# A change to a kernel

A Trainium2 kernel in Tile. Each change is traced through the code before it is run; then its result is given, and at the end why.

## The inputs

From the reference program:

~~~python
D_MODEL = 2048
BATCH = 1
SEQ = 256
DEPTH = 1
HEAD_DIM = 128
N_HEADS_DSA = 8
N_HEADS_MOBA = 8
KV_LATENT = 256
IDX_HEADS = 16
IDX_DIM = 64
DSA_TOPK_MAX = 256
MOBA_BLOCK = 256
MOBA_TOPK_MAX = 3
N_MEM = 256
N_HEADS_MEM = 4
D_FF = -(-8 * D_MODEL // (3 * 256)) * 256
ATTN_Q_BLOCK = 128
MOBA_Q_BLOCK = 64
DSA_WIDTH = N_HEADS_DSA * HEAD_DIM
MOBA_WIDTH = N_HEADS_MOBA * HEAD_DIM
MEM_WIDTH = N_HEADS_MEM * HEAD_DIM
SPLIT_SIZES = (DSA_WIDTH, KV_LATENT, IDX_HEADS * IDX_DIM, IDX_DIM, IDX_HEADS,
               MOBA_WIDTH, MOBA_WIDTH, MOBA_WIDTH, D_MODEL, D_MODEL)
IN_WIDTH = sum(SPLIT_SIZES)
ALPHA = (2.0 * DEPTH) ** 0.25
BETA = (8.0 * DEPTH) ** -0.25
LN_EPS = 1e-5
kernel_name = 'hybrid_dsa_moba_gated_deepnorm'
_drawn_inputs = setup_inputs
def setup_inputs(seed: int = 0) -> dict:
    key = jax.random.key(seed)
    ks = jax.random.split(key, 20)
    f32 = jnp.float32
    def nrm(k, shape, scale):
        return jax.random.normal(k, shape, f32) * scale
    v_off = sum(SPLIT_SIZES[:7])
    col_scale = jnp.ones((IN_WIDTH,), f32).at[v_off:v_off + MOBA_WIDTH].set(BETA)
    kv_scale = jnp.ones((2 * MEM_WIDTH,), f32).at[MEM_WIDTH:].set(BETA)
    return {
        'x': nrm(ks[0], (BATCH, SEQ, D_MODEL), 1.0),
        'mem': nrm(ks[1], (BATCH, N_MEM, D_MODEL), 1.0),
        'w_in': nrm(ks[2], (DEPTH, D_MODEL, IN_WIDTH), D_MODEL ** -0.5) * col_scale,
        'b_gate': nrm(ks[3], (DEPTH, 2, D_MODEL), 0.02),
        'kv_norm_g': 1.0 + nrm(ks[4], (DEPTH, KV_LATENT), 0.02),
        'idx_k_norm_g': 1.0 + nrm(ks[5], (DEPTH, IDX_DIM), 0.02),
        'idx_k_norm_b': nrm(ks[6], (DEPTH, IDX_DIM), 0.02),
        'w_uk': nrm(ks[7], (DEPTH, N_HEADS_DSA, HEAD_DIM, KV_LATENT), HEAD_DIM ** -0.5),
        'w_uv': nrm(ks[8], (DEPTH, N_HEADS_DSA, KV_LATENT, HEAD_DIM), BETA * KV_LATENT ** -0.5),
        'w_o_dsa': nrm(ks[9], (DEPTH, DSA_WIDTH, D_MODEL), BETA * DSA_WIDTH ** -0.5),
        'w_o_moba': nrm(ks[10], (DEPTH, MOBA_WIDTH, D_MODEL), BETA * MOBA_WIDTH ** -0.5),
        'w_out': nrm(ks[11], (DEPTH, D_MODEL, D_MODEL), BETA * D_MODEL ** -0.5),
        'w_q_mem': nrm(ks[12], (DEPTH, D_MODEL, MEM_WIDTH), D_MODEL ** -0.5),
        'w_kv_mem': nrm(ks[13], (DEPTH, D_MODEL, 2 * MEM_WIDTH), D_MODEL ** -0.5) * kv_scale,
        'w_o_mem': nrm(ks[14], (DEPTH, MEM_WIDTH, D_MODEL), BETA * MEM_WIDTH ** -0.5),
        'w_ffn_in': nrm(ks[15], (DEPTH, D_MODEL, 2 * D_FF), BETA * D_MODEL ** -0.5),
        'w_ffn_out': nrm(ks[16], (DEPTH, D_FF, D_MODEL), BETA * D_FF ** -0.5),
        'ln_g': 1.0 + nrm(ks[17], (DEPTH, 3, D_MODEL), 0.02),
        'ln_b': nrm(ks[18], (DEPTH, 3, D_MODEL), 0.02),
    }
def setup_inputs(seed=0):
    import zlib
    import numpy as np
    out = dict(_drawn_inputs(seed))
    spreads = {}
    factors = {'b_gate': 8.0, 'kv_norm_g': 8.0, 'idx_k_norm_g': 8.0, 'idx_k_norm_b': 8.0}
    for name, (base, spread) in spreads.items():
        noise = np.random.default_rng([zlib.crc32(name.encode()), seed]).standard_normal(out[name].shape)
        drawn = base * np.exp(spread * noise) if base else spread * noise
        out[name] = __import__('jax').numpy.asarray(drawn.astype(out[name].dtype))
    for name, factor in factors.items():
        out[name] = (out[name] * factor).astype(out[name].dtype)
    return out
~~~

## The kernel

This version passes the check below.

~~~python
from contextlib import ExitStack, nullcontext
import numpy as np
import concourse.bass as bass
import concourse.tile as tile
from concourse import mybir
from concourse._compat import with_exitstack
from concourse.masks import make_identity
F32 = mybir.dt.float32
F32R = mybir.dt.float32r
AF = mybir.ActivationFunctionType
ALU = mybir.AluOpType
AX = mybir.AxisListType
P = 128
S = 256
NT = S // P
D = 2048
ND = D // P
HD = 128
NH = 8
LAT = 256
IH = 16
IDIM = 64
TOPK = min(256, S // 4)
NMH = 4
DFF = 5632
C_QD, C_KV, C_QI = 0, 1024, 1280
C_KI, C_QM, C_KM, C_VM = 2304, 2384, 3408, 4432
C_GA, C_GB = 5456, 7504
ALPHA = float(2.0 ** 0.25)
EPS = 1e-5
SCALE = float(HD ** -0.5)
BIG = 1e30
TAKEN = -3e38
KC = 2
NTURN = 2
W = 512
class Side:
    def __init__(self):
        self.queue = []
    def add(self, gen):
        self.queue.append(gen)
    def step(self, n=1):
        while n > 0 and self.queue:
            try:
                next(self.queue[0])
                n -= 1
            except StopIteration:
                self.queue.pop(0)
    def finish(self):
        while self.queue:
            self.step(1)
@with_exitstack
def trunk(ctx: ExitStack, tc: tile.TileContext, a, out: bass.AP):
    nc = tc.nc
    const = ctx.enter_context(tc.tile_pool(name="const", bufs=1))
    big = ctx.enter_context(tc.tile_pool(name="big", bufs=14))
    stream = ctx.enter_context(tc.tile_pool(name="stream", bufs=3))
    work = ctx.enter_context(tc.tile_pool(name="work", bufs=2))
    acc = ctx.enter_context(tc.tile_pool(name="acc", bufs=4, space=bass.MemoryType.PSUM))
    aux = ctx.enter_context(tc.tile_pool(name="aux", bufs=4, space=bass.MemoryType.PSUM))
    dram = ctx.enter_context(tc.tile_pool(name="dram", bufs=6, space=bass.MemoryType.DRAM))
    side = Side()
    last = [None]
    lows = []
    later = []
    def flush():
        for g in list(later):
            try:
                next(g)
            except StopIteration:
                later.remove(g)
    count = [0]
    def nm(s):
        count[0] += 1
        return f"{s}_{count[0]}"
    def b8(dtype=F32R):
        return big.tile([P, D], dtype, tag="b8", name=nm("b8"))
    def ps_aux(dtype=F32):
        return aux.tile([P, W], dtype, tag="aux", name=nm("aux"))
    def ps_acc():
        return acc.tile([P, W], F32, tag="acc", name=nm("acc"))
    def stage(dtype=F32):
        return work.tile([P, W], dtype, tag="stage", name=nm("stage"), bufs=4)
    def f(ap):
        return ap.bitcast(F32)
    class Quad:
        def __init__(self, k=4, t=256):
            self.t = b8()
            self.mixed = False
            self.hi = self.t[:, :1024].rearrange("p (k t) -> p k t", k=k)
            self.lo = self.t[:, 1024:].rearrange("p (k t) -> p k t", k=k)
    def split(hi, lo, src, eng=None):
        nc.scalar.activation(hi, src, AF.Copy)
        return (eng or nc.vector).tensor_tensor(lo, src, f(hi), op=ALU.subtract)
    def behind():
        return tc.issue_after(lows[-1].ins) if lows else nullcontext()
    ident = const.tile([P, P], F32, name="ident")
    make_identity(nc, ident)
    identr = const.tile([P, P], F32R, name="identr")
    nc.vector.tensor_copy(identr, ident)
    mhalf = const.tile([P, 1], F32, name="mhalf")
    nc.gpsimd.memset(mhalf, -0.5)
    dist, dsel = [], []
    for tt in range(NT):
        k = P * (tt + 1)
        di = const.tile([P, k], F32, name=f"dist{tt}")
        nc.gpsimd.iota(di, pattern=[[-1, k]], base=tt * P, channel_multiplier=1,
                       allow_small_or_imprecise_dtypes=True)
        nc.gpsimd.affine_select(out=di, in_=di, pattern=[[-1, k]], compare_op=ALU.is_ge, fill=BIG,
                                base=tt * P, channel_multiplier=1)
        dist.append(di)
        dsel.append(const.tile([P, k], F32, name=f"dsel{tt}"))
    def row_of(src, n, name):
        t = const.tile([P, n], F32, name=name)
        nc.sync.dma_start(t, src.partition_broadcast(P))
        return t
    def bias_chunk(src):
        t = work.tile([P, W], F32, tag="bias", name=nm("bias"), bufs=3)
        nc.sync.dma_start(t, src.partition_broadcast(P))
        return t
    def rstd(dst, var, scale):
        nc.gpsimd.tensor_scalar(dst, var, scale, EPS, op0=ALU.mult, op1=ALU.add)
        nc.gpsimd.tensor_tensor(dst, dst, mhalf, op=ALU.pow)
    def to_quad(q, tt, src):
        p = ps_aux()
        for i in range(4):
            nc.tensor.transpose(p[:, i * P:(i + 1) * P], src[:, i * P:(i + 1) * P], ident)
        sl = slice(tt * P, (tt + 1) * P)
        pv = p.rearrange("p (k t) -> p k t", k=4)
        split(q.hi[:, :, sl], q.lo[:, :, sl], pv)
    def later_quad(q, tt, src):
        to_quad(q, tt, src)
        yield
    def turn(q, src, mixed=True):
        q.mixed = mixed
        yield from turned(q.hi, q.lo, src, mixed)
    def turned(hi, lo, src, mixed):
        n = src.shape[0]
        t = work.tile([P, S // 32, P], F32, tag="turn", name=nm("turn"), bufs=NTURN)[:, :n // 32]
        for i in range(4):
            nc.sync.dma_start(t[32 * i:32 * i + 32], src[:, i * P:(i + 1) * P].rearrange("(t i) c -> i t c", i=32))
        yield
        tr = work.tile([P, 4, S], F32, tag="tr", name=nm("tr"))[:, :, :n]
        v = t.rearrange("p t (j k) -> p k t j", k=4) if mixed else t.rearrange("p t (k j) -> p k t j", k=4)
        with behind():
            for i in range(4):
                nc.vector.transpose(tr[:, i, :], v[:, i])
        nc.scalar.activation(hi, tr, AF.Copy)
        yield
        nc.vector.tensor_tensor(lo, tr, f(hi), op=ALU.subtract)
    def spill():
        return dram.tile([S, W], F32, tag="spill", name=nm("spill"))
    def keep(d, tt, src):
        nc.sync.dma_start(d[tt * P:(tt + 1) * P, :], src)
    def chunk_in(pieces, c, n, held=False, mixed=False, fine=None, eng=None):
        raw = stream.tile([P, KC, W], F32, tag="raw", name=nm("raw"), bufs=5)
        at = 0
        for w in pieces:
            m = w.shape[1]
            if mixed:
                g = c * KC // 4
                rows = w[g * W:(g + 1) * W, :].rearrange("(p k) n -> p k n", k=4)[:, c * KC % 4:c * KC % 4 + KC, :]
            else:
                rows = w[c * KC * P:(c + 1) * KC * P, :].rearrange("(k p) n -> p k n", p=P)
            for k in ([slice(i, i + 1) for i in range(KC)] if fine else [slice(0, KC)]):
                last[0] = nc.sync.dma_start(raw[:, k, at:at + m], rows[:, k, :])
                if fine:
                    next(fine, None)
            at += m
        t = b8() if held else stream.tile([P, D], F32R, tag="hl", name=nm("hl"), bufs=4)
        hi, lo = [t[:, i * KC * W:(i + 1) * KC * W].rearrange("p (k n) -> p k n", k=KC) for i in range(2)]
        for k in ([slice(i, i + 1) for i in range(KC)] if fine else [slice(0, KC)]):
            ins = split(hi[:, k, :n], lo[:, k, :n], raw[:, k, :n], eng)
            if eng is None:
                lows.append(ins)
        return hi, lo
    def chunk_mm(o, act, tt, c, kts, n, w):
        hi, lo = w
        sl = slice(tt * P, (tt + 1) * P)
        for kk in range(KC):
            k = c * KC + kk
            q = act[k // 4]
            xh, xl = q.hi[:, k % 4, sl], q.lo[:, k % 4, sl]
            nc.tensor.matmul(o[:, :n], xh, hi[:, kk, :n], start=k == 0, stop=False)
            nc.tensor.matmul(o[:, :n], xh, lo[:, kk, :n], start=False, stop=False)
            nc.tensor.matmul(o[:, :n], xl, hi[:, kk, :n], start=False, stop=k == kts - 1)
    def product(act, pieces, steps=1, before=None, first=None, seq=0, stream_seq=0, done=None):
        n = sum(w.shape[1] for w in pieces)
        kts = pieces[0].shape[0] // P
        nchunk = kts // KC
        out = [ps_acc() for _ in range(NT)]
        for c in range(nchunk - seq):
            w = chunk_in(pieces, c, n, mixed=act[c * KC // 4].mixed, fine=first if c == 0 else None)
            if first is not None and c == 0:
                for _ in first:
                    pass
            if before is not None:
                before(c)
            for tt in range(NT):
                chunk_mm(out[tt], act, tt, c, kts, n, w)
            flush()
            side.step(steps)
        if seq:
            ws = []
            for i, c in enumerate(range(nchunk - seq, nchunk)):
                ws.append(chunk_in(pieces, c, n, held=i >= stream_seq, mixed=act[c * KC // 4].mixed))
                chunk_mm(out[0], act, 0, c, kts, n, ws[-1])
                side.step(steps)
            done(0, out[0])
            for i, c in enumerate(range(nchunk - seq, nchunk)):
                chunk_mm(out[1], act, 1, c, kts, n, ws[i])
                side.step(steps)
            done(1, out[1])
        elif done is not None:
            for tt in range(NT):
                done(tt, out[tt])
        return out
    def mm3(o, lh, ll, rh, rl, start, stop):
        nc.tensor.matmul(o, lh, rh, start=start, stop=False)
        nc.tensor.matmul(o, lh, rl, start=False, stop=False)
        nc.tensor.matmul(o, ll, rh, start=False, stop=stop)
    x, mem = a["x"][0], a["mem"][0]
    w_in = a["w_in"][0]
    xT = [Quad() for _ in range(4)]
    raw0 = stream.tile([P, NT, W], F32, tag="raw", name=nm("raw"), bufs=5)
    nc.sync.dma_start(raw0[:, 0, :], x[:P, :W])
    turns = {}
    def load_x(c, i):
        if c == 0 and i == 0:
            nc.sync.dma_start(raw0[:, 1, :], x[P:2 * P, :W])
            to_quad(xT[0], 0, raw0[:, 0, :])
        elif c == 0:
            to_quad(xT[0], 1, raw0[:, 1, :])
        if c in (1, 4, 7):
            j = (c + 2) // 3
            turns[j] = turn(xT[j], x[:, j * W:(j + 1) * W])
            next(turns[j])
        if c in (3, 6, 9):
            for _ in turns[c // 3]:
                pass
    ukT, uv = [], []
    def latent_weights():
        raw = b8(F32)
        rows = a["w_uk"][0].rearrange("h d c -> (h d) c")
        for i in range(4):
            nc.sync.dma_start(raw[32 * i:32 * i + 32].rearrange("p (t c) -> p t c", c=LAT // 4),
                              rows[:, i * LAT // 4:(i + 1) * LAT // 4].rearrange("(t i) c -> i t c", i=32))
        rawv = b8(F32)
        for cc in range(2):
            nc.sync.dma_start(rawv[:, cc * 1024:(cc + 1) * 1024].rearrange("p (h d) -> p h d", h=NH),
                              a["w_uv"][0].rearrange("h (c k) d -> k c h d", k=2)[cc])
        for _ in range(8):
            yield
        for cc in range(2):
            q = b8()
            tr = work.tile([P, 4, S], F32, tag="tr", name=nm("tr")).rearrange("p k t -> p (k t)")
            v = raw.rearrange("p (t j k) -> p k t j", k=2, j=32)[:, cc]
            with behind():
                for g in range(4):
                    nc.vector.transpose(tr[:, g * S:(g + 1) * S], v[:, g * 8:(g + 1) * 8])
            nc.scalar.activation(q[:, :1024], tr, AF.Copy)
            yield
            with behind():
                nc.vector.tensor_tensor(q[:, 1024:], tr, f(q[:, :1024]), op=ALU.subtract)
            ukT.append(q)
            yield
        for cc in range(2):
            q = b8()
            with behind():
                split(q[:, :1024], q[:, 1024:], rawv[:, cc * 1024:(cc + 1) * 1024])
            uv.append(q)
            yield
    def wide(wsrc, load, tail=2):
        out = [[ps_acc() for _ in range(NT)] for _ in range(2)]
        def mm(g, c, hi, lo):
            x_ = xT[c // 4]
            for tt in range(NT):
                sl = slice(tt * P, (tt + 1) * P)
                mm3(out[g][tt], x_.hi[:, c % 4, sl], x_.lo[:, c % 4, sl], hi[:, g * W:(g + 1) * W],
                    lo[:, g * W:(g + 1) * W], c == 0, c == ND - 1)
        held = []
        for c in range(ND):
            raw = stream.tile([P, 2 * W], F32, tag="raw", name=nm("raw"), bufs=5)
            t = stream.tile([P, D], F32R, tag="hl", name=nm("hl"), bufs=4)
            hi, lo = t[:, :2 * W], t[:, 2 * W:]
            parts = [slice(0, W), slice(W, 2 * W)] if c == 0 else [slice(0, 2 * W)]
            if c and c % 4 == 0:
                xT[c // 4].mixed = True
            for i, cs in enumerate(parts):
                rows = wsrc[c * P:(c + 1) * P, cs]
                if xT[c // 4].mixed:
                    rows = wsrc[c // 4 * W:(c // 4 + 1) * W, cs].rearrange("(p k) n -> p k n", k=4)[:, c % 4, :]
                last[0] = nc.sync.dma_start(raw[:, cs], rows)
                load(c, i)
            for cs in parts:
                lows.append(split(hi[:, cs], lo[:, cs], raw[:, cs]))
            if c < ND - tail:
                for g in range(2):
                    mm(g, c, hi, lo)
            else:
                held.append((c, hi, lo))
        for g in range(2):
            for h in held:
                mm(g, *h)
            yield out[g]
    qi = []
    for ps in wide(w_in[:, C_QI:C_KI], load_x):
        t = b8().rearrange("p (h t) -> p h t", h=8)
        for tt in range(NT):
            sl = slice(tt * P, (tt + 1) * P)
            qs = work.tile([P, 8, 2, IDIM], F32R, tag="tr", name=nm("tr"))
            pv = ps[tt].rearrange("p (h d) -> p h d", h=8)
            split(qs[:, :, 0, :], qs[:, :, 1, :], pv)
            for i in range(2):
                p = ps_aux(F32R)
                for j in range(4):
                    nc.tensor.transpose(p[:, j * P:(j + 1) * P],
                                        qs[:, i * 4 + j, :, :].rearrange("p a b -> p (a b)"), identr)
                pt = f(p).rearrange("p (h t) -> p h t", h=4)
                nc.scalar.activation(t[:, i * 4:i * 4 + 4, sl], pt, AF.Copy)
        qi.append(t)
    side.add(latent_weights())
    kvg = row_of(a["kv_norm_g"][0], LAT, "kvg")
    kig = row_of(a["idx_k_norm_g"][0], IDIM, "kig")
    kib = row_of(a["idx_k_norm_b"][0], IDIM, "kib")
    widx = const.tile([P, NT, IH], F32, name="widx")
    ckv = [stage()[:, :LAT] for _ in range(NT)]
    ckT = const.tile([P, 2, 2, S], F32R, name="ckT")
    kiA = const.tile([P, S], F32R, name="kiA")
    kiB = const.tile([P, S], F32R, name="kiB")
    ps = product(xT, [w_in[:, C_KV:C_QI], w_in[:, C_KI:C_QM]])
    for tt in range(NT):
        sl = slice(tt * P, (tt + 1) * P)
        p = ps[tt]
        junk = stage()
        ssq = work.tile([P, 1], F32, tag="ssq", name=nm("ssq"))
        nc.scalar.activation(junk[:, :LAT], p[:, :LAT], AF.Square, accum_out=ssq)
        r = work.tile([P, 1], F32, tag="rst", name=nm("rst"))
        rstd(r, ssq, 1.0 / LAT)
        nc.vector.scalar_tensor_tensor(ckv[tt], p[:, :LAT], r, kvg, op0=ALU.mult, op1=ALU.mult)
        st = work.tile([P, 6], F32, tag="st1", name=nm("st1"))
        mv = work.tile([P, 2], F32, tag="mv1", name=nm("mv1"))
        nc.vector.bn_stats(st, p[:, LAT:LAT + IDIM])
        nc.vector.bn_aggr(mv, st)
        r2 = work.tile([P, 1], F32, tag="rst2", name=nm("rst2"))
        rstd(r2, mv[:, 1:2], 1.0)
        kn = work.tile([P, IDIM], F32, tag="kn", name=nm("kn"))
        nc.vector.tensor_scalar(kn, p[:, LAT:LAT + IDIM], mv[:, 0:1], r2, op0=ALU.subtract, op1=ALU.mult)
        nc.vector.tensor_tensor(kn, kn, kig, op=ALU.mult)
        nc.vector.tensor_tensor(kn, kn, kib, op=ALU.add)
        nc.scalar.activation(widx[:, tt, :], p[:, LAT + IDIM:LAT + IDIM + IH], AF.Copy, scale=float(IH ** -0.5))
        ks = work.tile([P, 2, 2, IDIM], F32R, tag="ks", name=nm("ks"), bufs=1)
        nc.vector.tensor_copy(ks[:, 0, 0, :], kn)
        nc.vector.tensor_tensor(ks[:, 0, 1, :], kn, f(ks[:, 0, 0, :]), op=ALU.subtract)
        nc.vector.tensor_copy(ks[:, 1, 1, :], f(ks[:, 0, 0, :]))
        nc.vector.tensor_copy(ks[:, 1, 0, :], f(ks[:, 0, 1, :]))
        pk = ps_aux(F32R)
        for i in range(2):
            nc.tensor.transpose(pk[:, i * P:(i + 1) * P], ks[:, i, :, :].rearrange("p a b -> p (a b)"), identr)
        nc.vector.tensor_copy(kiA[:, sl], f(pk[:, 0:P]))
        nc.vector.tensor_copy(kiB[:, sl], f(pk[:, P:2 * P]))
        pc = ps_aux()
        for cc in range(2):
            nc.tensor.transpose(pc[:, cc * P:(cc + 1) * P], ckv[tt].rearrange("p (c k) -> p k c", k=2)[:, cc], ident)
        split(ckT[:, 0, :, sl], ckT[:, 1, :, sl], pc[:, :2 * P].rearrange("p (c t) -> p c t", c=2))
    khT, vh = [], []
    def latent_heads():
        for g in range(2):
            q = Quad()
            for i in range(2):
                p = ps_aux()
                for j in range(2):
                    h = g * 4 + i * 2 + j
                    for cc in range(2):
                        w = ukT[cc]
                        mm3(p[:, j * S:(j + 1) * S], w[:, h * P:(h + 1) * P], w[:, 1024 + h * P:1024 + (h + 1) * P],
                            ckT[:, 0, cc, :], ckT[:, 1, cc, :], cc == 0, cc == 1)
                pv = p.rearrange("p (k t) -> p k t", k=2)
                split(q.hi[:, 2 * i:2 * i + 2, :], q.lo[:, 2 * i:2 * i + 2, :], pv)
                yield
            khT.append(q)
        for g in range(2):
            q = Quad(k=2)
            for kt in range(NT):
                sl = slice(kt * P, (kt + 1) * P)
                p = ps_aux()
                for cc in range(2):
                    w = uv[cc]
                    mm3(p, ckT[:, 0, cc, sl], ckT[:, 1, cc, sl], w[:, g * W:(g + 1) * W],
                        w[:, 1024 + g * W:1024 + (g + 1) * W], cc == 0, cc == 1)
                split(q.hi[:, kt, :], q.lo[:, kt, :], p)
                yield
            vh.append(q)
    side.add(latent_heads())
    def heads(act, col, wsrc, steps=1, near=False):
        ps = product(act, [wsrc[:, col:col + W]], steps)
        q = Quad()
        d = None if near else spill()
        for tt in range(NT):
            s = stage()
            if near:
                nc.scalar.activation(s, ps[tt], AF.Copy)
                later.append(later_quad(q, tt, s))
            else:
                nc.scalar.activation(s.rearrange("p (a h j) -> p a h j", a=4, h=4),
                                     ps[tt].rearrange("p (h a j) -> p a h j", a=4, h=4), AF.Copy)
                keep(d, tt, s)
        if not near:
            later.append(turn(q, d, False))
        return q
    def attention(q, kT, v, bias, slopes, oT, causal):
        width = 384 if causal else 512
        PT = [b8()[:, :4 * width].rearrange("p (h t) -> p h t", h=4) for _ in range(2)]
        ss = []
        for tt in range(NT):
            sl = slice(tt * P, (tt + 1) * P)
            nk = P * (tt + 1) if causal else S
            per = W // nk
            s = work.tile([P, 4, S], F32, tag="s", name=nm("s"))[:, :, :nk]
            mx = work.tile([P, 4], F32, tag="mx", name=nm("mx"), bufs=4)
            sm = work.tile([P, 4], F32, tag="sm", name=nm("sm"), bufs=4)
            ss.append((s, mx, sm, nk))
            for b in range(4 // per):
                p = ps_aux()
                for j in range(per):
                    h = b * per + j
                    mm3(p[:, j * nk:(j + 1) * nk], q.hi[:, h, sl], q.lo[:, h, sl],
                        kT.hi[:, h, :nk], kT.lo[:, h, :nk], True, True)
                if bias is not None:
                    for j in range(per):
                        h = b * per + j
                        nc.vector.scalar_tensor_tensor(s[:, h, :], bias[tt], -slopes[h] / SCALE,
                                                       p[:, j * nk:(j + 1) * nk], op0=ALU.mult, op1=ALU.add)
                else:
                    nc.scalar.activation(s[:, b * per:(b + 1) * per, :],
                                         p.rearrange("p (h k) -> p h k", h=per), AF.Copy)
                yield
        for s, mx, sm, nk in ss:
            nc.vector.tensor_reduce(mx, s, axis=AX.X, op=ALU.max)
            nc.gpsimd.tensor_scalar(mx, mx, -SCALE, None, op0=ALU.mult)
        yield
        for s, mx, sm, nk in ss:
            for h in range(4):
                nc.scalar.activation(s[:, h, :], s[:, h, :], AF.Exp, bias=mx[:, h:h + 1], scale=SCALE,
                                     accum_out=sm[:, h:h + 1])
            nc.vector.reciprocal(sm, sm)
            yield
            if not causal:
                for h in range(4):
                    nc.vector.tensor_scalar(s[:, h, :], s[:, h, :], sm[:, h:h + 1], None, op0=ALU.mult)
        if causal:
            ds = [spill() for _ in range(NT)]
            for tt, (s, mx, sm, nk) in enumerate(ss):
                for kt in range(nk // P):
                    st = stage()
                    for h in range(4):
                        nc.vector.tensor_scalar(st.rearrange("p (a h j) -> p h a j", a=4, h=4)[:, h],
                                                s[:, h, kt * P:(kt + 1) * P].rearrange("p (a j) -> p a j", a=4),
                                                sm[:, h:h + 1], None, op0=ALU.mult)
                    keep(ds[kt], tt, st)
                    yield
            yield
            yield
            for kt in range(NT):
                sl = slice(kt * S, kt * S + S - kt * P)
                yield from turned(PT[0][:, :, sl], PT[1][:, :, sl], ds[kt][kt * P:], False)
                yield
        else:
            yield
            yield
        for tt, (s, mx, sm, nk) in enumerate([] if causal else ss):
            nkt = nk // P
            for b in range(nkt):
                p = ps_aux()
                hs = 4 // nkt
                for j in range(hs):
                    for kt in range(nkt):
                        o = (j * nkt + kt) * P
                        nc.tensor.transpose(p[:, o:o + P], s[:, b * hs + j, kt * P:(kt + 1) * P], ident)
                for kt in range(nkt):
                    pv = p.rearrange("p (h k t) -> p h k t", h=hs, k=nkt)[:, :, kt, :]
                    dst = [x[:, b * hs:(b + 1) * hs, kt * S + tt * P:kt * S + (tt + 1) * P] for x in PT]
                    split(dst[0], dst[1], pv)
                yield
        if causal:
            v = v[0]
            for b in range(2):
                p = ps_aux()
                for j in range(2):
                    h = b * 2 + j
                    o = p[:, j * S:(j + 1) * S]
                    hs = slice(h * HD, (h + 1) * HD)
                    mm3(o, v.hi[:, 0, hs], v.lo[:, 0, hs], PT[0][:, h, 0:S], PT[1][:, h, 0:S], True, False)
                    mm3(o[:, P:], v.hi[:, 1, hs], v.lo[:, 1, hs], PT[0][:, h, S:], PT[1][:, h, S:], False, True)
                split(oT.hi[:, 2 * b:2 * b + 2, :], oT.lo[:, 2 * b:2 * b + 2, :],
                      p.rearrange("p (h t) -> p h t", h=2))
                yield
            return
        ps = [ps_aux() for _ in range(4)]
        for kt in range(NT):
            while len(v) <= kt:
                yield
            ts = slice(kt * S, (kt + 1) * S)
            for h in range(4):
                hs = slice(h * HD, (h + 1) * HD)
                mm3(ps[h][:, :S], v[kt].hi[:, kt, hs], v[kt].lo[:, kt, hs], PT[0][:, h, ts], PT[1][:, h, ts],
                    kt == 0, kt == 1)
            yield
        for h in range(4):
            split(oT.hi[:, h, :], oT.lo[:, h, :], ps[h][:, :S])
    SLOPES = [2.0 ** (-8.0 * (i + 1) / NH) for i in range(NH)]
    qd = [None, None]
    oTa = [None, None]
    def dsa():
        for tt in range(NT):
            nk = P * (tt + 1)
            per = W // nk
            sl = slice(tt * P, (tt + 1) * P)
            sc = work.tile([P, S], F32, tag="score", name=nm("score"), bufs=1)[:, :nk]
            for b in range(IH // per):
                p = ps_aux()
                for j in range(per):
                    h = b * per + j
                    lhsT = qi[h // 8][:, h % 8, sl]
                    o = p[:, j * nk:(j + 1) * nk]
                    nc.tensor.matmul(o, lhsT, kiA[:, :nk], start=True, stop=False)
                    nc.tensor.matmul(o, lhsT, kiB[:, :nk], start=False, stop=True)
                r = stage()
                nc.scalar.activation(r, p, AF.Relu, scale=float(IDIM ** -0.5))
                for j in range(per):
                    h = b * per + j
                    w = widx[:, tt, h:h + 1]
                    rj = r[:, j * nk:(j + 1) * nk]
                    if h == 0:
                        nc.vector.tensor_scalar(sc, rj, w, None, op0=ALU.mult)
                    else:
                        nc.vector.scalar_tensor_tensor(sc, rj, w, sc, op0=ALU.mult, op1=ALU.add)
                yield
            nc.gpsimd.affine_select(out=sc, in_=sc, pattern=[[-1, nk]], compare_op=ALU.is_ge, fill=-BIG,
                                    base=tt * P, channel_multiplier=1)
            m8 = work.tile([P, 8], F32, tag="m8", name=nm("m8"))
            for _ in range(TOPK // 8):
                nc.vector.max(m8, sc)
                nc.vector.match_replace(sc, m8, sc, TAKEN)
                yield
            nc.vector.tensor_scalar(sc, sc, -2e38, BIG, op0=ALU.is_gt, op1=ALU.mult)
            nc.vector.tensor_tensor(dsel[tt], sc, dist[tt], op=ALU.max)
            yield
        for g in range(2):
            oTa[g] = Quad()
            yield from attention(qd[g], khT[g], [vh[g]], dsel, SLOPES[4 * g:4 * g + 4], oTa[g], True)
    for g in range(2):
        qd[g] = heads(xT, C_QD + g * W, w_in)
    side.finish()
    side.add(dsa())
    ma = [b8(F32) for _ in range(NT)]
    for j in range(4):
        bias = bias_chunk(a["b_gate"][0][0, j * W:(j + 1) * W])
        ps = product(xT, [w_in[:, C_GA + j * W:C_GA + (j + 1) * W]], 2)
        for tt in range(NT):
            nc.vector.tensor_tensor(ma[tt][:, j * W:(j + 1) * W], ps[tt], bias, op=ALU.add)
    oTb = [None, None]
    def moba(g, q, k, v):
        oTb[g] = Quad()
        yield from attention(q, k, [v], dist, SLOPES[4 * g:4 * g + 4], oTb[g], True)
    def values(act, col, wsrc, steps=1):
        ps = product(act, [wsrc[:, col:col + W]], steps)
        q = Quad(k=2)
        for tt in range(NT):
            split(q.hi[:, tt, :], q.lo[:, tt, :], ps[tt])
        return q
    for g in range(2):
        qm = heads(xT, C_QM + g * W, w_in, 2)
        km = heads(xT, C_KM + g * W, w_in, 2)
        vm = values(xT, C_VM + g * W, w_in, 2)
        side.add(moba(g, qm, km, vm))
        if g == 0:
            pass
    while oTa[1] is None or any(gen.__name__ == "dsa" for gen in side.queue):
        side.step(1)
    for tt in range(NT):
        nc.scalar.activation(ma[tt], ma[tt], AF.Sigmoid)
    for j in range(4):
        cs = slice(j * W, (j + 1) * W)
        ps = product(oTa, [a["w_o_dsa"][0][:, cs]], 2)
        for tt in range(NT):
            nc.vector.tensor_tensor(ma[tt][:, cs], ma[tt][:, cs], ps[tt], op=ALU.mult)
    mT = []
    for j in range(4):
        cs = slice(j * W, (j + 1) * W)
        bias = bias_chunk(a["b_gate"][0][1, cs])
        pg = product(xT, [w_in[:, C_GB + j * W:C_GB + (j + 1) * W]], 2)
        gb = []
        for tt in range(NT):
            g = stage()
            nc.vector.tensor_tensor(g, pg[tt], bias, op=ALU.add)
            gb.append(g)
        side.finish()
        for g in gb:
            nc.scalar.activation(g, g, AF.Sigmoid)
        ps = product(oTb, [a["w_o_moba"][0][:, cs]], 2)
        q = Quad()
        d = spill()
        for tt in range(NT):
            g = gb[tt]
            nc.vector.tensor_tensor(g, g, ps[tt], op=ALU.mult)
            nc.vector.tensor_tensor(g, g, ma[tt][:, cs], op=ALU.add)
            keep(d, tt, g)
        later.append(turn(q, d))
        q.mixed = True
        mT.append(q)
    tok = []
    def load_row(dst, src):
        for i in range(2):
            cs = slice(i * D // 2, (i + 1) * D // 2)
            with tc.issue_after(last[0].ins):
                nc.sync.dma_start(dst[:, cs], src[:, cs])
            yield
            yield
    def load_tok():
        for tt in range(NT):
            tok.append(b8(F32))
            yield from load_row(tok[tt], x[tt * P:(tt + 1) * P, :])
    class Norm:
        def __init__(self, i):
            self.i = i
            self.rows = []
            self.stats = [work.tile([P, 4, 6], F32, tag="lnst", name=nm("lnst")) for _ in range(NT)]
            self.quads = None
        def load(self):
            for src in (a["ln_g"], a["ln_b"]):
                self.rows.append(b8(F32))
                yield from load_row(self.rows[-1], src[0][self.i].partition_broadcast(P))
        def add(self, tt, j, p):
            cs = slice(j * W, (j + 1) * W)
            nc.vector.scalar_tensor_tensor(tok[tt][:, cs], tok[tt][:, cs], ALPHA, p, op0=ALU.mult, op1=ALU.add)
            nc.vector.bn_stats(self.stats[tt][:, j, :], tok[tt][:, cs])
        def scales(self, tt):
            mv = work.tile([P, 2], F32, tag="lnmv", name=nm("lnmv"))
            nc.vector.bn_aggr(mv, self.stats[tt])
            r = work.tile([P, 1], F32, tag="lnr", name=nm("lnr"))
            rstd(r, mv[:, 1:2], 1.0)
            return mv[:, 0:1], r
        def blocks(self, todo, sc):
            prev = None
            def op(tt, j, scalar, row, op0, op1):
                nonlocal prev
                t = tok[tt][:, j * W:(j + 1) * W]
                with tc.issue_after(prev.ins) if prev is not None else nullcontext():
                    prev = nc.vector.scalar_tensor_tensor(t, t, scalar, self.rows[row][:, j * W:(j + 1) * W],
                                                          op0=op0, op1=op1)
            for i in range(len(todo) + 2):
                if i >= 2:
                    tt, j = todo[i - 2]
                    op(tt, j, sc[tt][1], 1, ALU.mult, ALU.add)
                if i < len(todo):
                    tt, j = todo[i]
                    op(tt, j, sc[tt][0], 0, ALU.subtract, ALU.mult)
                if i >= 2:
                    yield todo[i - 2]
        def run(self, tts, lag):
            if self.quads is None:
                self.quads = [Quad() for _ in range(4)]
            sc = {tt: self.scales(tt) for tt in tts}
            done = []
            for tt, j in self.blocks([(tt, j) for j in range(4) for tt in tts], sc):
                done.append((tt, j))
                if len(done) > lag:
                    tt, j = done[-1 - lag]
                    to_quad(self.quads[j], tt, tok[tt][:, j * W:(j + 1) * W])
                yield
            for tt, j in done[-lag:]:
                to_quad(self.quads[j], tt, tok[tt][:, j * W:(j + 1) * W])
                yield
        def finish(self, tt):
            sc = {tt: self.scales(tt)}
            for tt, j in self.blocks([(tt, j) for j in range(4)], sc):
                cs = slice(j * W, (j + 1) * W)
                nc.sync.dma_start(out[0, tt * P:(tt + 1) * P, cs], tok[tt][:, cs])
    mem_quads = []
    def load_mem():
        for j in range(4):
            q = Quad()
            with tc.issue_after(last[0].ins):
                g = turn(q, mem[:, j * W:(j + 1) * W])
                next(g)
            mem_quads.append(q)
            yield
            for _ in g:
                yield
            yield
    n1 = Norm(0)
    side.add(load_tok())
    side.add(n1.load())
    for j in range(4):
        cs = slice(j * W, (j + 1) * W)
        ps = product(mT, [a["w_out"][0][:, cs]])
        for tt in range(NT):
            n1.add(tt, j, ps[tt])
        if j == 1:
            side.add(load_mem())
    side.finish()
    w_kv = a["w_kv_mem"][0]
    side.add(n1.run(range(NT), 4))
    side.step(2)
    kc = heads(mem_quads, 0, w_kv, 2)
    side.finish()
    x1T = n1.quads
    n2 = Norm(1)
    side.add(n2.load())
    qc = heads(x1T, 0, a["w_q_mem"][0], near=True)
    oTc = Quad()
    vcs = []
    side.add(attention(qc, kc, vcs, None, None, oTc, False))
    vc = Quad(k=2)
    def add_values(tt, p):
        split(vc.hi[:, tt, :], vc.lo[:, tt, :], p)
        vcs.append(vc)
    product(mem_quads, [w_kv[:, NMH * HD:]], 2, seq=2, stream_seq=2, done=add_values)
    wo = a["w_o_mem"][0]
    ws = {}
    def wo_chunk(j, c):
        if (j, c) not in ws:
            ws[j, c] = chunk_in([wo[:, j * W:(j + 1) * W]], c, W, held=True)
        return ws[j, c]
    for i in range(2):
        wo_chunk(i // 2, i % 2)
    side.finish()
    for tt in range(NT):
        for j in range(4):
            p = ps_acc()
            kts = NMH * HD // P
            for c in range(kts // KC):
                chunk_mm(p, [oTc], tt, c, kts, W, wo_chunk(j, c))
            n2.add(tt, j, p)
            side.step(2)
        side.finish()
        side.add(n2.run([tt], 4))
        side.step(1)
    x2T = n2.quads
    hT = []
    wf = a["w_ffn_in"][0]
    for j in range(DFF // W):
        gs = []
        def gate(tt, p):
            g = stage()
            nc.scalar.activation(g, p, AF.Silu)
            gs.append(g)
        if j == 0:
            product(x2T, [wf[:, j * W:(j + 1) * W]], seq=8, stream_seq=3, done=gate)
            side.finish()
        else:
            product(x2T, [wf[:, j * W:(j + 1) * W]], done=gate)
        pu = product(x2T, [wf[:, DFF + j * W:DFF + (j + 1) * W]])
        q = Quad()
        d = spill()
        for tt in range(NT):
            nc.vector.tensor_tensor(gs[tt], gs[tt], pu[tt], op=ALU.mult)
            keep(d, tt, gs[tt])
        later.append(turn(q, d))
        q.mixed = True
        hT.append(q)
    n3 = Norm(2)
    side.add(n3.load())
    for j in range(4):
        def finish(tt, p):
            n3.add(tt, j, p)
            if j == 3:
                n3.finish(tt)
        product(hT, [a["w_ffn_out"][0][:, j * W:(j + 1) * W]], seq=8 if j == 3 else 0, stream_seq=3, done=finish)
_INS = ["x", "mem", "w_in", "b_gate", "kv_norm_g", "idx_k_norm_g", "idx_k_norm_b", "w_uk", "w_uv", "w_o_dsa",
        "w_o_moba", "w_out", "w_q_mem", "w_kv_mem", "w_o_mem", "w_ffn_in", "w_ffn_out", "ln_g", "ln_b"]
def program(shapes):
    import concourse.bacc as bacc
    nc = bacc.Bacc("TRN2", target_bir_lowering=False, num_devices=1, dynamic_dma_scratch_size=2048)
    a = {n: nc.dram_tensor(f"in_{n}", s, F32, kind="ExternalInput").ap() for n, s in shapes.items()}
    out = nc.dram_tensor("out_0", (1, S, D), F32, kind="ExternalOutput").ap()
    with tile.TileContext(nc, schedule_with_timeline_sim=True) as tc:
        trunk(tc, a, out)
    return nc
def kernel(**inputs):
    from concourse.bass_utils import run_bass_kernel_spmd
    arrays = {n: np.ascontiguousarray(inputs[n]) for n in _INS}
    nc = program({n: v.shape for n, v in arrays.items()})
    r = run_bass_kernel_spmd(nc, [{f"in_{n}": v for n, v in arrays.items()}], core_ids=[0])
    return r.results[0]["out_0"]
~~~

## The check

Each version is built for the chip and then run in the instruction-level simulator with its race detector on. The run must end, and the outputs must be finite and agree with the reference within bounds. A version can fail by a data race, a semaphore race, a deadlock, NaN or inf, wrong values, a read of memory that it has not written, or a refusal by the build. The simulator fills memory that was never written with NaN and refuses most reads of bytes that still belong to an earlier tile. Tile gives a tile its slot at its first write; tiles of one tag take their slots in the order in which the code first writes them, while other ready work may be reordered; a deadlock over slots is found when the kernel is built.

## Change 1, to the kernel above

~~~diff
--- before.py
+++ after.py
@@ -738,25 +738,125 @@
         side.add(n2.run([tt], 4))
         side.step(1)
     x2T = n2.quads
+    FAST = (0, 1)
+    ORDER = (0, 2, 3, 1, 4, 5, 6, 7)
+    def fast_acts():
+        q = Quad()
+        for t, c in enumerate(FAST):
+            st = stage()
+            a11, a12 = [tok[0][:, (2 * c + i) * P:(2 * c + i + 1) * P] for i in range(2)]
+            a21, a22 = [tok[1][:, (2 * c + i) * P:(2 * c + i + 1) * P] for i in range(2)]
+            s1, s2, s3, s4 = [st[:, i * P:(i + 1) * P] for i in range(4)]
+            nc.vector.tensor_tensor(s1, a21, a22, op=ALU.add)
+            nc.vector.tensor_tensor(s2, s1, a11, op=ALU.subtract)
+            nc.vector.tensor_tensor(s3, a11, a21, op=ALU.subtract)
+            nc.vector.tensor_tensor(s4, a12, s2, op=ALU.subtract)
+            to_quad(q, t, st)
+        return q
+    class Banks:
+        def __init__(self, last_cell):
+            self.t, self.begun = {}, set()
+            self.last_cell = last_cell
+        def mm(self, name, x, w, stop=False):
+            if name not in self.t:
+                self.t[name] = ps_acc() if name[0] == "x" else ps_aux()
+            (xh, xl), (wh, wl) = x, w
+            mm3(self.t[name], xh, xl, wh, wl, name not in self.begun, stop)
+            self.begun.add(name)
+    def load_chunk(w, c, mixed=False):
+        raw = stream.tile([P, KC, W], F32, tag="raw", name=nm("raw"), bufs=5)
+        last[0] = nc.sync.dma_start(raw, w[c * KC * P:(c + 1) * KC * P, :].rearrange("(k p) n -> p k n", p=P))
+        return raw
+    def hl_tile():
+        t = stream.tile([P, D], F32R, tag="hl", name=nm("hl"), bufs=4)
+        return [t[:, i * KC * W:(i + 1) * KC * W].rearrange("p (k n) -> p k n", k=KC) for i in range(2)]
+    def act_of(q, k, tt):
+        sl = slice(tt * P, (tt + 1) * P)
+        return q.hi[:, k, sl], q.lo[:, k, sl]
+    def fast_cell(bk, act, sq, t, c, ws, stop):
+        q, k = act[c * KC // 4], c * KC % 4
+        a11, a12, a22 = act_of(q, k, 0), act_of(q, k + 1, 0), act_of(q, k + 1, 1)
+        s1, s2, s3, s4 = [act_of(sq, i, t) for i in range(4)]
+        r0, r1 = [load_chunk(w, c) for w in ws]
+        ha, la = hl_tile()
+        lows.append(split(ha, la, r0))
+        hb, lb = hl_tile()
+        tb = work.tile([P, 2, W], F32, tag="tr", name=nm("tr"))
+        nc.vector.tensor_tensor(tb[:, 0], r1[:, 0], r0[:, 0], op=ALU.subtract)
+        nc.vector.tensor_tensor(tb[:, 1], r1[:, 1], r1[:, 0], op=ALU.subtract)
+        hc, lc = hl_tile()
+        tcs = work.tile([P, 2, W], F32, tag="s", name=nm("s"))
+        nc.vector.tensor_tensor(tcs[:, 0], r1[:, 1], tb[:, 0], op=ALU.subtract)
+        nc.vector.tensor_tensor(tcs[:, 1], r0[:, 1], tcs[:, 0], op=ALU.subtract)
+        b22 = work.tile([P, 2, W], F32R, tag="s", name=nm("s"))
+        split(b22[:, 0], b22[:, 1], r1[:, 1])
+        split(hb, lb, tb)
+        lows.append(split(hc, lc, tcs))
+        bk.mm("m1", a11, (ha[:, 0], la[:, 0]), stop)
+        bk.mm("m5", s1, (hb[:, 0], lb[:, 0]), stop)
+        bk.mm("m7", s3, (hb[:, 1], lb[:, 1]), stop)
+        bk.mm("m6", s2, (hc[:, 0], lc[:, 0]), stop)
+        bk.mm("x11", a12, (ha[:, 1], la[:, 1]))
+        bk.mm("x12", s4, (b22[:, 0], b22[:, 1]))
+        bk.mm("x21", a22, (hc[:, 1], lc[:, 1]))
+    def plain_cell(bk, act, c, ws, stop):
+        q, k = act[c * KC // 4], c * KC % 4
+        for n, w in enumerate(ws):
+            raw = load_chunk(w, c)
+            hi, lo = hl_tile()
+            lows.append(split(hi, lo, raw))
+            for tt in range(NT):
+                for kk in range(KC):
+                    bk.mm(f"x{tt + 1}{n + 1}", act_of(q, k + kk, tt), (hi[:, kk], lo[:, kk]), stop and kk == KC - 1)
+            flush()
+            side.step(1)
+    def sums(bk):
+        m = bk.t
+        c11, c12, c21, c22 = [stage() for _ in range(4)]
+        nc.scalar.activation(c11, m["m1"], AF.Copy)
+        nc.vector.tensor_tensor(c12, c11, m["m6"], op=ALU.add)
+        nc.vector.tensor_tensor(c21, c12, m["m7"], op=ALU.add)
+        nc.vector.tensor_tensor(c12, c12, m["m5"], op=ALU.add)
+        nc.vector.tensor_tensor(c22, c21, m["m5"], op=ALU.add)
+        return c11, c12, c21, c22
     hT = []
     wf = a["w_ffn_in"][0]
+    sq = None
     for j in range(DFF // W):
         gs = []
         def gate(tt, p):
             g = stage()
             nc.scalar.activation(g, p, AF.Silu)
             gs.append(g)
+        q = Quad()
+        d = spill()
         if j == 0:
             product(x2T, [wf[:, j * W:(j + 1) * W]], seq=8, stream_seq=3, done=gate)
             side.finish()
+            sq = fast_acts()
+            pu = product(x2T, [wf[:, DFF + j * W:DFF + (j + 1) * W]])
+            for tt in range(NT):
+                nc.vector.tensor_tensor(gs[tt], gs[tt], pu[tt], op=ALU.mult)
+                keep(d, tt, gs[tt])
         else:
-            product(x2T, [wf[:, j * W:(j + 1) * W]], done=gate)
-        pu = product(x2T, [wf[:, DFF + j * W:DFF + (j + 1) * W]])
-        q = Quad()
-        d = spill()
-        for tt in range(NT):
-            nc.vector.tensor_tensor(gs[tt], gs[tt], pu[tt], op=ALU.mult)
-            keep(d, tt, gs[tt])
+            ws = [wf[:, j * W:(j + 1) * W], wf[:, DFF + j * W:DFF + (j + 1) * W]]
+            bk = Banks(None)
+            for i, c in enumerate(ORDER):
+                if c in FAST:
+                    fast_cell(bk, x2T, sq, FAST.index(c), c, ws, c == FAST[-1])
+                    flush()
+                    side.step(1)
+                    if c == FAST[-1]:
+                        cs = sums(bk)
+                else:
+                    plain_cell(bk, x2T, c, ws, i == len(ORDER) - 1)
+            for tt in range(NT):
+                g, u = cs[2 * tt:2 * tt + 2]
+                nc.vector.tensor_tensor(g, g, bk.t[f"x{tt + 1}1"], op=ALU.add)
+                nc.scalar.activation(g, g, AF.Silu)
+                nc.vector.tensor_tensor(u, u, bk.t[f"x{tt + 1}2"], op=ALU.add)
+                nc.vector.tensor_tensor(g, g, u, op=ALU.mult)
+                keep(d, tt, g)
         later.append(turn(q, d))
         q.mixed = True
         hT.append(q)
~~~

### Trace

**Step 1. Hunk by hunk.**
- `fast_acts`: one new `Quad()` (tag `b8`, pool `big`, 14 slots), two `stage()` tiles, and `to_quad` through `aux`.
- `Banks`: names starting with `x` go to `ps_acc()` (4 banks), `m` names go to `ps_aux()` (4 banks).
- `load_chunk`, `hl_tile`: tags `raw` (5) and `hl` (4).
- `fast_cell`: two `raw`, three `hl`, one tile of tag `tr` (work, 2 slots), two of tag `s` (2 slots).
- `plain_cell`: one `raw` and one `hl` per weight, then `flush()`.
- `sums`: four `stage()` tiles (4 slots).
- FFN loop: j=0 keeps two products and adds `sq = fast_acts()`. For j≥1 the cells run in `ORDER`. `q = Quad()` and `spill()` move earlier.

**Step 2. Does the algebra hold?** With r0=(b11,b21) and r1=(b12,b22):
- `tb[:,0]`=b12−b11 and `tb[:,1]`=b22−b12.
- `tcs[:,0]`=b22−b12+b11=t2 and `tcs[:,1]`=b21−t2.
- s1=a21+a22, s2=s1−a11, s3=a11−a21, s4=a12−s2.

C11=m1+a12·b21. C12=m1+m6+m5+s4·b22. C21=m1+m6+m7+a22(b21−t2). C22=m1+m6+m7+m5. `sums` builds exactly these, and `x11`, `x12`, `x21` carry the remaining terms. The unpacking `cs[2 * tt:2 * tt + 2]` gives (c11,c12), then (c21,c22). The values are right.

**Step 3. Are the blocks the right ones?** Chunk c covers rows 256c onward. `act[c * KC // 4]` and `c * KC % 4` give feature blocks 2c and 2c+1, which match `tok[..][:, (2 * c + i) * P:...]`. `x2T` is filled by `to_quad`, so it is unmixed, and `load_chunk` reads unmixed rows. `fast_acts` follows `side.finish()`, so both halves of `tok` hold the normalised values; `n3.add` changes them only later. `to_quad(q, t, st)` puts s_i at `hi[:, i, t*P:...]`, where `act_of(sq, i, t)` reads it.

**Step 4. PSUM groups.** Each name owns one [P,512] fp32 tile, that is, one bank. Per j: m1, m5, m7, m6 fill aux; x11, x12, x21, then x22 (first in `plain_cell`, c=2) fill acc. `start` is set by `name not in self.begun`. The Trainium skill's PSUM page says a first matmul clears the written bits of its whole bank, and no second group shares one here. The x groups stop at c=7, kk=1; the m groups stop at c=1, before `sums`. Each vector add in `sums` and the tail has one PSUM input, inside the skill's limit. No GpSimd instruction touches PSUM.

**Step 5. Small slots.** `hl`: three of four per fast cell. `raw`: two of five. `s`: `tcs` and `b22`, both released by the same cell's splits and matmuls. `stage` at j≥1: four live, released after `keep`; nothing inside the cells takes a stage. Tile sizes in `tr` and `s` are 2·512·4 = 4096 bytes, equal to the existing [P,4,256] fp32, so SBUF does not grow.

**Step 6. How many `b8` tiles live through the FFN?** `tok` holds 2 (needed by n3). `x2T` holds 4, read in every j through 10. `sq` holds 1, read in fast cells through j=10. Total 7, so 7 of 14 slots remain for `hT`. Each `hT[j]` is read only by the final `product(hT, ...)`. Thus `hT[0]` to `hT[6]` fit, and `hT[7]` has no slot until part of `x2T` or `sq` is released in j=10.

The moved `q = Quad()` itself takes nothing: the slot comes at the first write, in `turned`.

**Step 7. How did the code before the change survive that count?** There 2+4=6 left room for `hT[0..7]`. `hT[8]` waited at `nc.scalar.activation(hi, tr, AF.Copy)`, holding a `tr` slot; `hT[9]` then held the other. The matmuls for j=10 used only `raw`, `hl` and acc, so they could proceed past the blocked copies and free `x2T`. The waiting was harmless because no matmul on `x2T` depended on a `tr` slot. Is this still so?

**Step 8. It is not: `tb = work.tile([P, 2, W], F32, tag="tr", ...)`.** `tb` feeds hb/lb and tcs, hence the cell's matmuls. The first-write order for `tr` is fixed by the code. In iteration j:
- fast c=0 writes tb(j,0); its `flush()` starts the turn of `hT[j-1]` with the DMA reads.
- plain c=2, n=0, `flush()`: the transposes write tr(hT[j-1]) and the copy to `hi` follows.
- plain c=2, n=1, `flush()`: the `lo` subtract, the last reader.
- fast c=1 writes tb(j,1).

First trip, j=1: tb(1,0), tr(hT0), tb(1,1). `hT[0]` has a b8 slot, so tr is released. Middle trip, j=7: `hT[6]` takes the fourteenth b8 slot and still releases tr.

j=8: tb(8,0), then tr(hT7). Its copy needs a fifteenth b8, so tr(hT7) stays held. tb(8,1) passes through the other slot.

j=9: tb(9,0) passes through that slot. tr(hT8) takes it, and its copy must follow `hT[7]` in b8 order, so it is held too. tb(9,1) now finds both `tr` slots held.

**Step 9. Can anything break the cycle?** tb(9,1) waits for the release of tr(hT7) or tr(hT8). Those wait for a b8 slot. The b8 holders are `tok` (n3), `hT[0..6]` (final product), and `x2T` and `sq` (j=10 cells).

tb(10,0) is behind tb(9,1) in tag order, so the j=10 fast cell cannot build hb. The x acc tiles of j=9 also need c=1 finished before their readers release them, so the j=10 x tiles and the final product get no acc bank. Reordering other ready work does not help, since first writes within a tag keep code order. The cycle closes.

Even without `sq` the same would happen one iteration later: hT8 and hT9 hold both `tr` slots before tb(10,1), while b8 gets no early release. At that point x2T[1] is still needed for nothing after c=3 of j=10, so one b8 might be freed there; the extra `sq` removes that margin, since the stall comes in j=9.

**Step 10. Weighing.** The algebra, indices, banks and operand rules close. The slot cycle between `b8` and `tr` is independent of timing, and the build meets it before any simulated value. The forecast is a deadlock over slots, found when the kernel is built, at the `tb` tile of the second fast cell of j=9.

Verdict before the run: it deadlocks (chance of passing: 5 in 100).

### Result

The version deadlocked.

~~~text
DeadlockException: Deadlock detected!
Tile b8_1302_8458 (needed by I-8868, InstActivation from kernel.py::148) is waiting for a slot of tag 'b8' of pool 'big' (bufs=14); all of that tag's slots are held by b8_1022_6803, b8_1078_7134, b8_1134_7465, b8_1190_7796, b8_1246_8127, b8_689_4608, b8_699_4686, b8_901_6015, b8_902_6016, b8_903_6017, b8_904_6018, b8_917_6129, b8_943_6305, b8_966_6472.
Tile raw_1460_9356 (needed by I-9357, InstDMACopy from kernel.py::768) is waiting for a slot of tag 'raw' of pool 'stream' (bufs=5); all of that tag's slots are held by raw_1442_9253, raw_1443_9255, raw_1454_9305, raw_1456_9322, raw_1458_9339.
Tile tr_1446_9261 (needed by I-9262, InstTensorTensor from kernel.py::785) is waiting for a slot of tag 'tr' of pool 'work' (bufs=2); all of that tag's slots are held by tr_1378_8863, tr_1434_9194.
If the tiles on a line above must be live at the same time, raise bufs= for their tag or give some of them another tag.
  line 884, in kernel: nc = program({n: v.shape for n, v in arrays.items()})
  line 878, in program: with tile.TileContext(nc, schedule_with_timeline_sim=True) as tc:
~~~

## Trying a fix

Step 9 found it. The fourteen held `b8` slots are steps 6 and 8's count. `tr_1378_8863` feeds the blocked copy I-8868, so it is the turn of `hT[7]`; `tr_1434_9194` is that of `hT[8]`. `tr_1446_9261`, needed by I-9262, is the `tb` of j=9's second fast cell.

~~~diff
--- before.py
+++ after.py
@@ -782,14 +782,15 @@
         lows.append(split(ha, la, r0))
         hb, lb = hl_tile()
-        tb = work.tile([P, 2, W], F32, tag="tr", name=nm("tr"))
-        nc.vector.tensor_tensor(tb[:, 0], r1[:, 0], r0[:, 0], op=ALU.subtract)
-        nc.vector.tensor_tensor(tb[:, 1], r1[:, 1], r1[:, 0], op=ALU.subtract)
+        tb = [work.tile([P, W], F32, tag="bias", name=nm("bias"), bufs=3) for _ in range(KC)]
+        nc.vector.tensor_tensor(tb[0], r1[:, 0], r0[:, 0], op=ALU.subtract)
+        nc.vector.tensor_tensor(tb[1], r1[:, 1], r1[:, 0], op=ALU.subtract)
         hc, lc = hl_tile()
         tcs = work.tile([P, 2, W], F32, tag="s", name=nm("s"))
-        nc.vector.tensor_tensor(tcs[:, 0], r1[:, 1], tb[:, 0], op=ALU.subtract)
+        nc.vector.tensor_tensor(tcs[:, 0], r1[:, 1], tb[0], op=ALU.subtract)
         nc.vector.tensor_tensor(tcs[:, 1], r0[:, 1], tcs[:, 0], op=ALU.subtract)
         b22 = work.tile([P, 2, W], F32R, tag="s", name=nm("s"))
         split(b22[:, 0], b22[:, 1], r1[:, 1])
-        split(hb, lb, tb)
+        for i in range(KC):
+            split(hb[:, i], lb[:, i], tb[i])
         lows.append(split(hc, lc, tcs))
         bk.mm("m1", a11, (ha[:, 0], la[:, 0]), stop)
~~~

The `bias` tag has three slots of [P, 512] fp32 and no user after the gates, so `tb` takes two and SBUF does not grow. No FFN matmul then waits for `tr`: `hT[7]` and `hT[8]` may hold both slots until j=10 releases `x2T` and `sq`. Five freed `b8` slots take `hT[7]` to `hT[10]` and the first norm row; the second waits for the last product, as before. What remains is a hidden race or the rounding of the fast form. Chance of passing: 85 in 100.

The patched version passed the check.

The run confirms that the slot cycle is gone and shows no second fault; the patched version was not run on a chip. The patch cures the fault and keeps every fast cell. The forecast's "No FFN matmul then waits for `tr`" is too wide: the final `product(hT, ...)` reads tiles turned through `tr`. It holds for the matmuls on `x2T`.

## Why change 1 failed

The rule comes from the stated check: tiles of one tag are first written in code order, so although other ready work may be reordered, a later tile of a tag cannot pass an earlier one that lacks a slot. A tile whose release waits for another pool must therefore not block the readers that free that pool. Before the change turns could also hold `tr` while waiting for `b8`, but no matmul on `x2T` needed a `tr` tile, so `x2T` was always released. The change made `tb` such a tile.

On a chip. The build stops while the instructions are being ordered, so no program exists and nothing reaches a chip.

The trace in hindsight. Steps 6, 8 and 9 decided it: the count of 14 holders, both `tr` slots and the blocked `tb` of j=9 all agree with the message. Step 9 is wrong where it says "Even without `sq` the same would happen one iteration later" and "b8 gets no early release". Without `sq`, `hT[7]` fits; in j=10, chunks 2 and 3 run before chunk 1 and are the last readers of `x2T[1]`, so its slot goes to `hT[8]`, whose `tr` slot then comes free. The step's own next sentence half admits this. The version without `sq` is not run. The pass of the patched version supports the algebra and operand checks of steps 2 to 4.

To carry over. When a change borrows an existing tag, list who can hold that tag's slots while waiting for a slot of another tag or pool, and count the long-lived tiles there up to the last iteration. Then see whether the work that would release those tiles itself needs the borrowed tag.
